# Loading and rounding the two resident input-projection blocks in four contraction quarters interleaved with the modulation blocks

A Trainium2 kernel in raw Bass, reviewed for correctness before it was run.

## The reference

~~~python
import jax, jax.numpy as jnp
from jax import lax
import numpy as np
D_MODEL = 1024
BATCH = 1
SEQ = 256
DEPTH = 1
GRID_W = 64
CTX_LEN = 256
EPS = 1e-6
GROUP_DIM = 64
CONV_GROUPS = 4
CONV_W = CONV_GROUPS * GROUP_DIM
CONV_K = 3
SGU_GROUPS = 4
SGU_W = SGU_GROUPS * GROUP_DIM
CHUNK = 128
NA_HEADS = 8
NA_HEAD_DIM = GROUP_DIM
NA_W = NA_HEADS * NA_HEAD_DIM
NA_KH = 8
NA_KW = 16
MIX_W = CONV_W + SGU_W + NA_W
IN_W = 3 * CONV_W + 2 * SGU_W + 3 * NA_W
PEER_HEADS = 8
PEER_NKEYS = 128
PEER_N = PEER_NKEYS * PEER_NKEYS
PEER_DKEY = 256
PEER_TOPK = 16
TOKEN_BLOCK = 128
kernel_name = "hybrid_conv_sgu_natten_peer_dit"
def rmsnorm(x, g):
    xf = x.astype(jnp.float32)
    y = xf * lax.rsqrt(jnp.mean(xf * xf, axis=-1, keepdims=True) + EPS)
    return (y * g.astype(jnp.float32)).astype(x.dtype)
def group_rmsnorm(y, g, groups):
    shp = y.shape
    y = rmsnorm(y.reshape(*shp[:-1], groups, shp[-1] // groups), g.reshape(groups, -1))
    return y.reshape(shp)
def split_proj(p):
    a = p[..., :3 * CONV_W]
    s = p[..., 3 * CONV_W:3 * CONV_W + 2 * SGU_W]
    qkv = p[..., 3 * CONV_W + 2 * SGU_W:]
    return a, s, qkv
def to_heads(qkv):
    b, t, _ = qkv.shape
    q, k, v = jnp.split(qkv, 3, axis=-1)
    return (q.reshape(b, t, NA_HEADS, NA_HEAD_DIM), k.reshape(b, t, NA_HEADS, NA_HEAD_DIM),
            v.reshape(b, t, NA_HEADS, NA_HEAD_DIM))
def short_conv_mixer(p, w):
    gate_b, gate_c, xin = jnp.split(p, 3, axis=-1)
    z = jnp.pad(gate_c * xin, ((0, 0), (1, 1), (0, 0)))
    conv = z[:, :-2] * w[0] + z[:, 1:-1] * w[1] + z[:, 2:] * w[2]
    return gate_b * conv
def spatial_gating_mixer(p, w_s, b_s, g_v):
    b, t, _ = p.shape
    u, v = jnp.split(jax.nn.gelu(p), 2, axis=-1)
    v = group_rmsnorm(v, g_v, SGU_GROUPS)
    v = v.reshape(b, t // CHUNK, CHUNK, SGU_GROUPS, GROUP_DIM)
    mixed = jnp.einsum('gpq,bnqgc->bnpgc', w_s, v) + b_s.T[None, None, :, :, None]
    return u * mixed.reshape(b, t, SGU_W)
def neighbourhood_attention(q, k, v, kc, vc, rpb):
    b, t, h, dh = q.shape
    rows = t // GRID_W
    kh = min(NA_KH, rows)
    scale = dh ** -0.5
    qg = q.reshape(b, rows, GRID_W, h, dh)
    kg = k.reshape(b, rows, GRID_W, h, dh)
    vg = v.reshape(b, rows, GRID_W, h, dh)
    cols = jnp.arange(GRID_W)
    col_start = jnp.clip(cols - NA_KW // 2, 0, GRID_W - NA_KW)
    col_idx = col_start[:, None] + jnp.arange(NA_KW)[None, :]
    rpb_c = rpb[:, :, col_idx - cols[:, None] + (NA_KW - 1)]
    def row_step(r):
        rs = jnp.clip(r - kh // 2, 0, rows - kh)
        q_r = lax.dynamic_index_in_dim(qg, r, axis=1, keepdims=False)
        k_n = lax.dynamic_slice_in_dim(kg, rs, kh, axis=1)[:, :, col_idx]
        v_n = lax.dynamic_slice_in_dim(vg, rs, kh, axis=1)[:, :, col_idx]
        bias = rpb_c[:, rs + jnp.arange(kh) - r + (NA_KH - 1)]
        s_loc = jnp.einsum('bqhd,biqjhd->bhqij', q_r, k_n) * scale
        s_loc = s_loc + jnp.transpose(bias, (0, 2, 1, 3))[None]
        s_ctx = jnp.einsum('bqhd,bkhd->bhqk', q_r, kc) * scale
        s = jnp.concatenate([s_loc.reshape(b, h, GRID_W, kh * NA_KW), s_ctx], axis=-1)
        pr = jax.nn.softmax(s.astype(jnp.float32), axis=-1).astype(v.dtype)
        p_loc = pr[..., :kh * NA_KW].reshape(b, h, GRID_W, kh, NA_KW)
        p_ctx = pr[..., kh * NA_KW:]
        return (jnp.einsum('bhqij,biqjhd->bqhd', p_loc, v_n)
                + jnp.einsum('bhqk,bkhd->bqhd', p_ctx, vc))
    out = lax.map(row_step, jnp.arange(rows))
    return jnp.transpose(out, (1, 0, 2, 3, 4)).reshape(b, t, h * dh)
def context_attention(qc, kc, vc):
    s = jnp.einsum('bqhd,bkhd->bhqk', qc, kc) * (NA_HEAD_DIM ** -0.5)
    pr = jax.nn.softmax(s.astype(jnp.float32), axis=-1).astype(vc.dtype)
    return jnp.einsum('bhqk,bkhd->bqhd', pr, vc).reshape(qc.shape[0], qc.shape[1], NA_W)
def merge_heads(y_conv, y_sgu, y_na, out_norm_g, w_out):
    y = jnp.concatenate([y_conv, y_sgu, y_na], axis=-1)
    return group_rmsnorm(y, out_norm_g, MIX_W // GROUP_DIM) @ w_out
def peer_ffn(h, w_q, sub_keys, u_tab, v_tab):
    n, d = h.shape
    blocks = h.reshape(n // TOKEN_BLOCK, TOKEN_BLOCK, d)
    def block_step(hb):
        q = (hb @ w_q).reshape(TOKEN_BLOCK, PEER_HEADS, 2, PEER_DKEY // 2)
        s = jnp.einsum('thpd,hpkd->thpk', q, sub_keys).astype(jnp.float32)
        top_s, top_i = lax.top_k(s, PEER_TOPK)
        cand_s = (top_s[:, :, 0, :, None] + top_s[:, :, 1, None, :]).reshape(TOKEN_BLOCK, PEER_HEADS, -1)
        cand_i = (top_i[:, :, 0, :, None] * PEER_NKEYS + top_i[:, :, 1, None, :]).reshape(TOKEN_BLOCK, PEER_HEADS, -1)
        best_s, best_pos = lax.top_k(cand_s, PEER_TOPK)
        expert = jnp.take_along_axis(cand_i, best_pos, axis=-1)
        g = jax.nn.softmax(best_s, axis=-1)
        act = jax.nn.gelu(jnp.einsum('thkd,td->thk', u_tab[expert], hb))
        wgt = g.astype(act.dtype) * act
        return jnp.einsum('thk,thkd->td', wgt, v_tab[expert])
    return lax.map(block_step, blocks).reshape(n, d)
def setup_inputs(seed: int = 0) -> dict:
    key = jax.random.key(seed)
    ks = jax.random.split(key, 21)
    D = D_MODEL
    def nrm(k, shape, s):
        return jax.random.normal(k, shape, jnp.float32) * s
    return {
        "x": nrm(ks[0], (BATCH, SEQ, D), 1.0),
        "c": nrm(ks[1], (BATCH, D), 1.0),
        "ctx": nrm(ks[2], (BATCH, CTX_LEN, D), 1.0),
        "c_ctx": nrm(ks[3], (D,), 1.0),
        "ada_w": nrm(ks[4], (DEPTH, D, 6 * D), 0.5 * D ** -0.5),
        "ada_b": nrm(ks[5], (DEPTH, 6 * D), 0.02),
        "norm1_g": 1.0 + nrm(ks[6], (DEPTH, D), 0.05),
        "w_in": nrm(ks[7], (DEPTH, D, IN_W), D ** -0.5),
        "conv_w": nrm(ks[8], (DEPTH, CONV_K, CONV_W), CONV_K ** -0.5),
        "sgu_w": nrm(ks[9], (DEPTH, SGU_GROUPS, CHUNK, CHUNK), CHUNK ** -0.5),
        "sgu_b": 1.0 + nrm(ks[10], (DEPTH, SGU_GROUPS, CHUNK), 0.1),
        "sgu_norm_g": 1.0 + nrm(ks[11], (DEPTH, SGU_W), 0.05),
        "na_rpb": nrm(ks[12], (DEPTH, NA_HEADS, 2 * NA_KH - 1, 2 * NA_KW - 1), 0.2),
        "out_norm_g": 1.0 + nrm(ks[13], (DEPTH, MIX_W), 0.05),
        "w_out": nrm(ks[14], (DEPTH, MIX_W, D), MIX_W ** -0.5),
        "norm2_g": 1.0 + nrm(ks[15], (DEPTH, D), 0.05),
        "peer_wq": nrm(ks[16], (DEPTH, D, PEER_HEADS * PEER_DKEY), D ** -0.5),
        "peer_subkeys": nrm(ks[17], (DEPTH, PEER_HEADS, 2, PEER_NKEYS, PEER_DKEY // 2), (PEER_DKEY // 2) ** -0.5),
        "peer_u": nrm(ks[18], (DEPTH, PEER_N, D), D ** -0.5),
        "peer_v": nrm(ks[19], (DEPTH, PEER_N, D), 0.5),
        "final_norm_g": 1.0 + nrm(ks[20], (D,), 0.05),
    }
def reference(x, c, ctx, c_ctx, ada_w, ada_b, norm1_g, w_in, conv_w, sgu_w, sgu_b, sgu_norm_g,
              na_rpb, out_norm_g, w_out, norm2_g, peer_wq, peer_subkeys, peer_u, peer_v,
              final_norm_g):
    b, t, d = x.shape
    xc = ctx
    for l in range(DEPTH):
        last = l == DEPTH - 1
        sh1, sc1, g1, sh2, sc2, g2 = jnp.split((jax.nn.silu(c) @ ada_w[l] + ada_b[l])[:, None, :], 6, axis=-1)
        csh1, csc1, cg1, csh2, csc2, cg2 = jnp.split(jax.nn.silu(c_ctx) @ ada_w[l] + ada_b[l], 6, axis=-1)
        h = rmsnorm(x, norm1_g[l]) * (1.0 + sc1) + sh1
        hc = rmsnorm(xc, norm1_g[l]) * (1.0 + csc1) + csh1
        a_l, s_l, qkv_l = split_proj(h @ w_in[l])
        a_c, s_c, qkv_c = split_proj(hc @ w_in[l])
        q, k, v = to_heads(qkv_l)
        qc, kc, vc = to_heads(qkv_c)
        y = merge_heads(short_conv_mixer(a_l, conv_w[l]),
                        spatial_gating_mixer(s_l, sgu_w[l], sgu_b[l], sgu_norm_g[l]),
                        neighbourhood_attention(q, k, v, kc, vc, na_rpb[l]),
                        out_norm_g[l], w_out[l])
        x = x + g1 * y
        h2 = rmsnorm(x, norm2_g[l]) * (1.0 + sc2) + sh2
        if last:
            x = x + g2 * peer_ffn(h2.reshape(-1, d), peer_wq[l], peer_subkeys[l], peer_u[l], peer_v[l]).reshape(x.shape)
        else:
            yc = merge_heads(short_conv_mixer(a_c, conv_w[l]),
                             spatial_gating_mixer(s_c, sgu_w[l], sgu_b[l], sgu_norm_g[l]),
                             context_attention(qc, kc, vc),
                             out_norm_g[l], w_out[l])
            xc = xc + cg1 * yc
            hc2 = rmsnorm(xc, norm2_g[l]) * (1.0 + csc2) + csh2
            f = peer_ffn(jnp.concatenate([h2.reshape(-1, d), hc2.reshape(-1, d)], axis=0),
                         peer_wq[l], peer_subkeys[l], peer_u[l], peer_v[l])
            n_lat = b * t
            x = x + g2 * f[:n_lat].reshape(x.shape)
            xc = xc + cg2 * f[n_lat:].reshape(xc.shape)
    return rmsnorm(x, final_norm_g)
_drawn_inputs = setup_inputs
def setup_inputs(seed=0):
    import zlib
    import numpy as np
    out = dict(_drawn_inputs(seed))
    spreads = {}
    factors = {'sgu_b': 4.66, 'sgu_norm_g': 6.662, 'na_rpb': 4.662, 'out_norm_g': 2.932, 'norm2_g': 2.743}
    for name, (base, spread) in spreads.items():
        noise = np.random.default_rng([zlib.crc32(name.encode()), seed]).standard_normal(out[name].shape)
        drawn = base * np.exp(spread * noise) if base else spread * noise
        out[name] = __import__('jax').numpy.asarray(drawn.astype(out[name].dtype))
    for name, factor in factors.items():
        out[name] = (out[name] * factor).astype(out[name].dtype)
    return out
~~~

## The kernel before

This version passed the check below.

Parts that the change does not touch are left out, as marked.

~~~python
from contextlib import ExitStack
import concourse.bass as bass
from concourse import mybir
F32 = mybir.dt.float32
F32R = mybir.dt.float32r
U32 = mybir.dt.uint32
ALU = mybir.AluOpType
ACT = mybir.ActivationFunctionType
AX = mybir.AxisListType
P = 128
D = 1024
KD = D // P
T = 256
TB = T // P
CTX = 256
KEYS = T + CTX
HEADS, HD = 8, 64
CONV_T = 2
SGU_G = 4
EPS = 1e-6
PH = 8
NK = 128
TOPK = 16
LISTS = 2 * PH
BLK = 256
RING = 4
SIDE = 2
NEG = -1.0e30
LOWEST = -3.0e38
SLOTS = 8
BANKS = 4
CHUNKS = NK
GT = 4
SUB = 32
SUBS = 3
ND = T - SUB * SUBS
ND1 = ND - P
ROWS = PH // 4 * TOPK
DOTS = SUBS * ROWS
GROUPS = ND // GT
MERGE = CHUNKS - GROUPS
A_AT = 8192
SCRATCH = (24576 - A_AT) // ND
EXP_AT = 56
TURN_AT = 72
EARLY = 32
GATHER = 4
WIDE_GATHER = 8
LATE = GROUPS - 1
OUT_BANKS = ((4, 3), (5, 3), (6, 2))
assert A_AT + CHUNKS * ND <= 28672 and EXP_AT < TURN_AT < MERGE
COL_C = 0
COL_ADA_B = COL_C + 2 * KD
COL_N1 = COL_ADA_B + 6 * KD
COL_N2 = COL_N1 + KD
COL_OG = COL_N2 + KD
COL_CONV = COL_OG + KD
COLS = COL_CONV + 3 * CONV_T
SH1, SC1, G1, SH2, SC2, G2 = range(6)
W_IN_BLOCKS = 11
OWN = (("w_in", 4), ("w_in", 3))
ASIDE = ("ada", 4 * G2)
def schedule():
    steps = [("x_squares", 0)]
    behind = []
    splits = []
    def ada(b):
        steps.append(("ada", b))
        behind.append(b)
    def turn():
        if behind:
            b = behind.pop(0)
            steps.append(("spread" if b // 4 == G2 else "column", b))
    for i in range(4):
        ada(4 * SC1 + i)
        if i == 0:
            steps.append(("stat1", 0))
        if i == 1:
            steps.append(("in_part", 0))
        ada(4 * SH1 + i)
        turn()
        turn()
        if i == 0:
            steps += [("split", n) for n in range(len(OWN))]
        steps.append(("scaled_h", i))
        if i >= 2:
            steps.append(("in_part", i - 1))
    steps += [("split", len(OWN)), ("in_part", 3)]
    later = [4 * s + b for s in (G1, SH2, SC2) for b in range(4)]
    for b in (4, 3, 1, 2, 0, 5, 6, 7, 8, 9, 10):
        steps.append(("w_in", b))
        splits.append(("w_in", b))
        if b == 3:
            steps.append(("ctx_squares", 0))
        if b == 4:
            steps.append(("split", len(OWN) + 1))
        elif b != 3 and len(splits) + 1 < W_IN_BLOCKS:
            steps.append(("split", len(splits) + 1))
        turn()
        turn()
        if b == 0:
            steps.append(("gating", 0))
        if b == 9:
            steps += [("squares", 0), ("squares", 1)]
        if b in (7, 8):
            ada(later.pop(0))
        if b not in (3, 4, 10):
            ada(later.pop(0))
        if b == 2:
            steps.append(("stat1", 1))
        if b == 0:
            steps.append(("context", 0))
        if b == 9:
            steps += [("group", 0), ("group", 1)] + [("quarter", q) for q in range(4)]
# ... lines 115 to 147 left out
    for b in range(PH):
        steps.append(("w_q", b))
        turn()
        if b == 0:
            steps.append(("split", q0 + 3))
        if b == 0:
            steps.append(("keys", 0))
        if b == 0:
            steps.append(("split", q0 + 4))
        elif b >= 3 and b < 6:
            steps.append(("split", q0 + b + 2))
        if b >= 2:
            steps.append(("keys", b - 1))
        if b == 3:
            steps += [("rows_turned", n) for n in range(2)]
        if b in (4, 5):
            ada(4 * G2 + b - 2)
    turn()
    steps.append(("keys", PH - 1))
    return steps, splits
def blocks_of(steps):
    out = []
    for kind, b in steps:
        if kind == "w_out":
            out += [("w_out", n) for n in range(4)]
        elif kind in ("ada", "w_in", "w_q"):
            out.append((kind, b))
    out = [b for b in out if b not in OWN]
    for n, b in enumerate(OWN):
        out.insert(2 + n, b)
    waiting = [("ada", 4 * G2 + 1)]
    out = [b for b in out if b not in waiting and b != ASIDE]
    out_first = out.index(("w_out", 0))
    early = out[:out_first]
    side = [("ada", 4 * s + b) for s in (G1, SH2, SC2) for b in range(4)][:10]
    first_side = early.index(side[0]) - RING + 0.5
    asked = {}
    for n, b in enumerate(early):
        mine = [m for m in early[:n] if m not in OWN and (m in side) == (b in side)]
        depth = SIDE if b in side else RING
        if b in OWN or len(mine) < depth:
            asked[b] = first_side if b in side else -1
        else:
            asked[b] = early.index(mine[-depth])
    early = sorted(early, key=lambda b: asked[b])
    out = early + out[out_first:]
    at = out.index(("w_q", RING - 1)) + 1
    out[at:at] = waiting
    out.insert(out.index(("w_q", 0)), ASIDE)
    first = out.index(("w_q", 0))
    second = [b for b in out[first:] if b not in waiting]
    return out, [[b for b in out if b not in second + side and b not in OWN and b != ASIDE], second, side]
LAST_TWO = (4 * SC2 + 2, 4 * SC2 + 3)
def row_slot(n):
    return n % GATHER if n < EARLY else (n - EARLY) % WIDE_GATHER
def row_pace(n):
    before_gates = DOTS - LATE
    if n < EARLY:
        return 10 + 6 * n // 5
    if n < before_gates:
        return row_pace(EARLY - 1) + (3 * (n - EARLY) + 3) // 2
    if n < before_gates + WIDE_GATHER:
        return row_pace(before_gates - 1) + n - before_gates + 1
    return None
def row_fill(n):
    return sum(row_slot(m) == row_slot(n) for m in range(n + 1))
def bank_uses(steps):
# ... lines 215 to 218 left out
    def ring(name, banks=(0, 1, 2, 3)):
        put(name, banks[turn[0] % len(banks)])
        turn[0] += 1
    sections = {SC1: 4, SH1: 5, G1: 6, SH2: 7, SC2: 6}
    for kind, n in steps:
        if kind == "stat1":
# ... lines 225 to 246 left out
        elif kind == "score_pair":
            for e in range(2):
                put(("scores", 2 * n + e), (4, 2)[n % 2] + e)
        elif kind == "turned_pair":
            for e in range(2):
# ... lines 252 to 256 left out
            put((kind, n), (2, 3, 0, 3)[n])
        elif kind == "out_part":
            if n in (0, 2):
                for m in (n, n + 1):
                    put(("w_out", m), 4 + m)
        elif kind == "w_out":
            pass
        elif kind == "stat2":
            put((kind, 0), 0)
        elif kind == "x1_turned":
            for j in range(4):
                put((kind, j), (1, 2, 3, 7)[j])
        elif kind in ("squares", "split", "weight_rest", "context", "ctx_squares", "yn", "yn_round", "yn_rest", "quarter", "scores", "scaled_h", "x_squares"):
            pass
        elif kind == "keys":
            put((kind, n), 4 + n % 4)
        elif kind == "ada" and n in (4 * G2, 4 * G2 + 1):
            put((kind, n), 4 + n % 2)
        elif kind == "ada" and n in LAST_TWO:
            put((kind, n), n % 2)
        else:
            if (kind, n) == ("w_q", 0):
                turn[0] = 0
            ring((kind, n))
    return place, used
def build(nc, x_t, ctx_t, cols, rows, sgu_gain, final_gain, constants, sgu_wt, bias_mask, ada_w, w_in,
# ... lines 283 to 285 left out
    place, used = bank_uses(steps)
    ring_of = {block: n for ring in rings for n, block in enumerate(ring)}
    sources = {"ada": ada_w, "w_in": w_in, "w_out": w_out, "w_q": w_q}
    v_rows = peer_v.rearrange("(a b) d -> a b d", b=NK)
    q0 = splits.index(("w_q", 0))
    def whole(n):
        return sum(kind != "w_out" for kind, _ in splits[:n + 1])
    def last_read(block_name):
        kind, b = block_name
        if kind == "w_in":
            return ("w_in", b, 1 if b >= 7 else 0)
        return ("w_out", 3) if kind == "w_out" else block_name
    with ExitStack() as stack:
        def sbuf(name, shape, dtype=F32):
            return stack.enter_context(nc.sbuf_tensor(name, shape, dtype))
        def sem(name):
            return stack.enter_context(nc.semaphore(name))
        bank = [stack.enter_context(nc.psum_tensor(f"bank{b}", [P, 512], F32)) for b in range(8)]
        with ExitStack() as views:
            def view(name, size, dtype=F32R):
                return views.enter_context(nc.sbuf_tensor(name, [P, size], dtype))
# ... lines 307 to 320 left out
        A = sbuf("A", [P, 32768])
# ... lines 322 to 329 left out
        H = part(KD * KEYS).rearrange("p (k t) -> p k t", k=KD)
        H_lo = h_low[:, :].rearrange("p (k t) -> p k t", k=KD)
        C0 = part(KD * CTX).rearrange("p (k t) -> p k t", k=KD)
        YR = part(KD * T).rearrange("p (k t) -> p k t", k=KD)
        YS = part(KD * T).rearrange("p (k t) -> p k t", k=KD)
        cv_at = at[0]
        CV = part(6 * T).rearrange("p (k t) -> p k t", k=6)
        Z = part(CONV_T * (T + 2)).rearrange("p (k t) -> p k t", k=CONV_T)
        SU = part(2 * T).rearrange("p (k t) -> p k t", k=2)
        SV = part(TB * BLK).rearrange("p (b c) -> p b c", b=TB)
        Q = part(4 * T).rearrange("p (k t) -> p k t", k=4)
        K = part(4 * KEYS).rearrange("p (k t) -> p k t", k=4)
        V = part(4 * 512).rearrange("p (c n) -> p c n", c=4)
        PR = part(3 * KEYS).rearrange("p (b n) -> p b n", b=3)
        PT = part(3 * KEYS).rearrange("p (b c n) -> p b c n", b=3, c=4)
# ... lines 345 to 348 left out
        SVS = PT[:, 0, :, :].rearrange("p c n -> p (c n)").rearrange("p (b c) -> p b c", b=TB)
        sgb_row = PR[0:1, 0:2, :]
        g2_row = A[0:1, 12288:12288 + D]
        WR = part(RING * KD * BLK, 24576).rearrange("p (s k n) -> p s k n", s=RING, k=KD)
# ... lines 353 to 357 left out
        SQ = part(KD * KEYS, 15364).rearrange("p (k t) -> p k t", k=KD)
        YN = A[:, 2048:4096].rearrange("p (k t) -> p k t", k=KD)
        H2 = A[:, 4096:6144].rearrange("p (k t) -> p k t", k=KD)
        SK = A[:, 6144:8192].rearrange("p (l n) -> p l n", l=LISTS)
        QP = A[:, 8192:12288].rearrange("p (l t) -> p l t", l=LISTS)
        S = A[:, 28672:32768].rearrange("p (b l n) -> p b l n", b=TB, l=LISTS)
        BIG = A[:, 24576:26624]
        PICK = A[:, 24576:25600]
# ... lines 366 to 380 left out
        BM = bias[:, :, :].rearrange("p s d -> p (s d)").rearrange("p (h b n) -> p h b n", h=HEADS, b=TB)
# ... lines 382 to 397 left out
        OT = A[:, A_AT:A_AT + KD * ND].rearrange("p (m t) -> p m t", t=ND)
# ... lines 399 to 440 left out
        eps = sbuf("eps", [P, 1])
        gms = sbuf("gms", [P, 3, TB * SGU_G])
        nmax = sbuf("nmax", [P, HEADS * TB])
        psum_ = sbuf("psum_", [P, HEADS * TB])
        pinv = sbuf("pinv", [P, HEADS * TB])
        top_v = sbuf("top_v", [P, TB, 2, TOPK])
        top_i = sbuf("top_i", [P, TB, 2, TOPK], U32)
        gsum = sbuf("gsum", [P, 2, TB * PH])
        fsum = sbuf("fsum", [P, 3, TB * 2])
        consts_in, x_in, ctx_in, cols_in, gating_in, bias_in, subkeys_in, g2_row_in = map(
            sem, ("consts_in", "x_in", "ctx_in", "cols_in", "gating_in", "bias_in", "subkeys_in", "g2_row_in"))
        own_split = sem("own_split")
        aside_full = sem("aside_full")
        own_full = [sem(f"own_full{n}") for n in range(len(OWN))]
        ring_full = [[sem(f"ring{r}_full{s}") for s in range((RING, RING, SIDE)[r])] for r in range(3)]
        bank_full = [sem(f"bank_full{b}") for b in range(8)]
        bank_free = [sem(f"bank_free{b}") for b in range(8)]
        dve_done = sem("dve_done")
        weight_rounded, weight_split, h_full, h_rounded, ctx_ready = map(
            sem, ("weight_rounded", "weight_split", "h_full", "h_rounded", "ctx_ready"))
        query_split = sem("query_split")
        quarter_rounded, quarter_split, first_quarter_split = map(
            sem, ("quarter_rounded", "quarter_split", "first_quarter_split"))
        yn_rounded, yn_split = sem("yn_rounded"), sem("yn_split")
        x_summed, ctx_squared, ctx_summed = map(sem, ("x_summed", "ctx_squared", "ctx_summed"))
        silu_zero, silu_ready, sq_ready, root_ready, h_ready, mrow_ready = map(
# ... lines 467 to 490 left out
        block = stack.enter_context(nc.Block())
        def opened(eng, name):
            b, use = place[name]
            if use:
                eng.wait_ge(bank_free[b], use)
            return bank[b]
        def full(eng, name):
            b, use = place[name]
            eng.wait_ge(bank_full[b], use + 1)
            return bank[b]
        def fill_sem(name):
            return bank_full[place[name][0]]
        def free_sem(name):
            return bank_free[place[name][0]]
        def which(block_name):
            return [block_name in ring for ring in rings].index(True)
        def raw(block_name):
            if block_name in OWN:
                return own[:, OWN.index(block_name)]
            if block_name == ASIDE:
                return aside
            r = which(block_name)
            return (WR, WR2, side_raw)[r][:, ring_of[block_name] % (RING, RING, SIDE)[r]]
        def low(block_name):
            if block_name in OWN:
                return own_lo[:, OWN.index(block_name)]
            return (WR_lo, WR2_lo)[which(block_name)][:, ring_of[block_name] % RING]
        def landed(eng, block_name):
            if block_name in OWN:
                eng.wait_ge(own_full[OWN.index(block_name)], 16)
            elif block_name == ASIDE:
                eng.wait_ge(aside_full, 16)
            else:
                n, r = ring_of[block_name], which(block_name)
                depth = (RING, RING, SIDE)[r]
                eng.wait_ge(ring_full[r][n % depth], 16 * (n // depth + 1))
        @block.sync
        def _(sp):
            sp.dma_start(colv[:, :], cols).then_inc(cols_in, 16)
            sp.dma_start(X1, x_t).then_inc(x_in, 16)
            sp.dma_start(con[:, :], constants).then_inc(consts_in, 16)
            for n, (matrix, b) in enumerate(blocks):
                if (matrix, b) in OWN:
                    sp.dma_start(raw((matrix, b)), sources[matrix][b]).then_inc(own_full[OWN.index((matrix, b))], 16)
                elif (matrix, b) == ASIDE:
                    old = place[("w_in", W_IN_BLOCKS - 1, 1)]
                    sp.wait_ge(bank_full[old[0]], old[1] + 1)
                    sp.dma_start(aside, sources[matrix][b]).then_inc(aside_full, 16)
                else:
                    slot, r = ring_of[(matrix, b)], which((matrix, b))
                    depth = (RING, RING, SIDE)[r]
                    if slot >= depth:
                        old = place[last_read(rings[r][slot - depth])]
                        sp.wait_ge(bank_full[old[0]], old[1] + 1)
                    elif r == 1:
                        old = place[("attend", 3)]
                        sp.wait_ge(bank_full[old[0]], old[1] + 1)
                    sp.dma_start(raw((matrix, b)), sources[matrix][b]).then_inc(ring_full[r][slot % depth], 16)
                if n == 2 * RING + 2:
                    sp.dma_start(C0, ctx_t).then_inc(ctx_in, 16)
                if n == 2 * RING + 4:
                    sp.dma_start(sgb_row, rows[:, 0:2 * KEYS].rearrange("a (e n) -> a e n", e=2)).then_inc(gating_in, 16)
                    sp.dma_start(sg_gain, sgu_gain).then_inc(gating_in, 16)
                    sp.dma_start(swt, sgu_wt).then_inc(gating_in, 16)
                if (matrix, b) == ("w_q", PH - 1):
                    old, use = place[("w_q", 2)]
                    sp.wait_ge(bank_full[old], use + 1)
# ... lines 558 to 600 left out
        def _(pe):
            def weights(block_name):
                landed(pe, block_name)
                return raw(block_name)
            def split_weights(block_name):
                n = splits.index(block_name)
                if n < q0 + 3:
                    pe.wait_ge(weight_split, whole(n) - len(OWN))
                else:
                    pe.wait_ge(query_split, n - q0 - 2)
# ... lines 611 to 618 left out
            def contract(o, lhs, rhs, ready=None):
# ... lines 620 to 623 left out
                return mm
            def ada(b):
                o = opened(pe, ("ada", b))
                w = weights(("ada", b))
                for k in range(KD):
                    q = slice(32 * (k % 4), 32 * (k % 4) + 32)
                    mm = pe.matmul(o[q, 0:BLK], csil[:, k, :], w[:, k, :], start=(k < 4), stop=(k >= 4),
                                   tile_position=(0, 32 * (k % 4)))
                mm.then_inc(fill_sem(("ada", b)), 1)
            ada_blocks = [b for kind, b in steps if kind == "ada"]
            def column(b):
# ... lines 635 to 686 left out
            def in_part(i):
                (tokens_hi, tokens_lo), (dims_hi, dims_lo) = ((weight_hi[n], low(b)) for n, b in enumerate(OWN))
                pe.wait_ge(own_split, len(OWN) * (i + 1))
                o = [opened(pe, b + (0,)) if i == 0 else bank[place[b + (0,)][0]] for b in OWN]
                for k in (2 * i, 2 * i + 1):
# ... lines 692 to 725 left out
            def score_pair(j):
# ... lines 727 to 734 left out
                for e in range(2):
                    pp = slice(HD * e, HD * e + HD)
                    pe.matmul(o[e][:, :], Q[pp, hp, tb * P:(tb + 1) * P], K[pp, hp, :], start=False, stop=True,
                              skip_group_check=True).then_inc(fill_sem(("scores", 2 * j + e)), 1)
            def turned_pair(j):
                for v in (2 * j, 2 * j + 1):
# ... lines 741 to 841 left out
            for kind, n in steps:
                if kind == "stat1":
# ... lines 844 to 846 left out
                    pe.matmul(o[:, 0:T], ones, SQ[:, 0, n * T:(n + 1) * T], start=True, stop=True)\
                      .then_inc(fill_sem((kind, n)), 1)
                elif kind == "ada":
                    if n == 4 * SC1:
                        pe.wait_ge(silu_ready, 1)
                    ada(n)
                elif kind == "column":
                    column(n)
# ... lines 855 to 858 left out
                elif (kind, n) in OWN:
                    pass
                elif kind == "w_in":
                    in_projection(n)
                elif kind == "gating":
                    gating()
                elif kind == "score_pair":
                    score_pair(n)
                elif kind == "turned_pair":
                    turned_pair(n)
                elif kind == "attend_pair":
                    attend_pair(n)
                elif kind in ("squares", "split", "weight_rest", "context", "ctx_squares", "yn", "yn_round", "yn_rest", "quarter", "scores", "scaled_h",
                              "x_squares"):
                    pass
                elif kind == "group":
                    group_sums(n)
                elif kind == "out_part":
                    out_part(n)
                elif kind == "w_out":
                    out_projection()
                elif kind == "stat2":
                    second_stat()
                elif kind == "x1_turned":
                    turned_x1()
# ... lines 884 to 993 left out
        def _(act):
# ... lines 995 to 998 left out
            act.wait_ge(eps_ready, 1)
            def round_h(part, of=range(KD)):
                for k in of:
                    act.wait_ge(h_full, KD * part + k + 1)
                    act.activation(h_hi[part][:, k, :], H[:, k, part * T:(part + 1) * T], ACT.Copy)\
                       .then_inc(h_rounded, 1)
            def projection(b):
                for half in range(2 if b >= 7 else 1):
# ... lines 1007 to 1013 left out
                    elif b in (5, 6):
                        ins = act.activation(Q[:, 2 * (b - 5):2 * (b - 5) + 2, :], two, ACT.Copy, scale=HD ** -0.5)
                    elif b in (7, 8):
                        ins = act.activation(K[:, 2 * (b - 7) + half, :], o[:, :], ACT.Copy)
                    elif b in (9, 10):
                        ins = act.activation(V[:, 2 * half:2 * half + 2, (b - 9) * BLK:(b - 8) * BLK], two, ACT.Copy)
                    else:
                        ins = act.activation(CV[:, 2 * b:2 * b + 2, :], two, ACT.Copy)
                    ins.then_inc(free_sem(name), 1)
                act.wait_ge(free_sem(name), place[name][1] + 1)
                act.sem_inc(proj_ready, 1)
                if b == 4:
                    act.activation(SVS, SV, ACT.Square).then_inc(sv_ready, 1)
                if b == 3:
                    act.wait_ge(gms_ready, 1)
                    act.activation(gms[:, 1, :], gms[:, 0, :], ACT.Sqrt, bias=eps[:, :], scale=1.0 / HD)\
                       .then_inc(svroot_ready, 1)
            def round_h2(k):
                act.wait_ge(h2_ready, k + 1)
                act.activation(h2_hi[:, k, :], H2[:, k, :], ACT.Copy).then_inc(h2_hi_ready, 1)
            ada_seen = 0
            for kind, n in steps:
                if kind == "split":
                    block_name = splits[n]
                    if hi_free[n]:
                        name = hi_free[n]
                        full(act, last_read(name) if name in splits else name)
                    landed(act, block_name)
                    act.activation(weight_hi[n], raw(block_name), ACT.Copy).then_inc(weight_rounded, 1)
                elif kind == "x_squares":
                    act.wait_ge(x_in, 16)
                    act.activation(SQ[:, :, 0:T], X1, ACT.Square).then_inc(sq_ready, 1)
                elif kind == "scaled_h":
                    round_h(0, (2 * n, 2 * n + 1))
                elif kind == "quarter":
                    name, kk = ("w_out", n // 4), slice(n % 4 * 2, n % 4 * 2 + 2)
                    if n % 4 == 0:
                        free = hi_free[splits.index(name)]
                        if free:
                            full(act, last_read(free))
                        landed(act, name)
                    act.activation(weight_hi[splits.index(name)][:, kk, :], raw(name)[:, kk, :],
                                   ACT.Copy).then_inc(quarter_rounded, 1)
                elif kind == "yn_round" or kind == "yn":
                    for k in (n,) if kind == "yn_round" else (2 * n, 2 * n + 1):
                        act.wait_ge(yn_ready, k + 1)
                        act.activation(yn_hi[:, k, :], YN[:, k, :], ACT.Copy).then_inc(yn_rounded, 1)
                elif kind == "ctx_squares":
                    act.wait_ge(ctx_in, 16)
                    act.activation(SQ[:, :, T:KEYS], C0, ACT.Square).then_inc(ctx_squared, 1)
# ... lines 1064 to 1069 left out
                elif kind == "ada":
                    o = full(act, (kind, n))
                    act.activation(mrow[:, ada_seen % 2, :], o[:, 0:BLK], ACT.Copy).then_inc(mrow_ready, 1)
                    ada_seen += 1
                    act.wait_ge(mrow_ready, ada_seen)
# ... lines 1075 to 1121 left out
                elif kind == "rows_turned":
                    o = full(act, (kind, n))
                    act.activation(turned_tokens[:, n * 512:(n + 1) * 512], o[:, :], ACT.Copy).then_inc(rows_copied, 1)
                    act.wait_ge(rows_copied, n + 1)
                    act.sem_inc(free_sem((kind, n)), 1)
# ... lines 1127 to 1132 left out
                elif kind == "keys":
                    o = full(act, (kind, n))
                    act.activation(S[:, :, 2 * n:2 * n + 2, :].rearrange("p b l n -> p b (l n)"),
                                   o[:, :].rearrange("p (b n) -> p b n", b=TB), ACT.Copy).then_inc(keys_ready, 1)
                    act.wait_ge(keys_ready, n + 1)
                    act.sem_inc(free_sem((kind, n)), 1)
# ... lines 1139 to 1205 left out
            for tb in range(TB):
# ... lines 1207 to 1211 left out
                act.activation(fsum[:, 2, tb:tb + 1], fsum[:, 1, tb:tb + 1], ACT.Sqrt, bias=eps[:, :], scale=1.0 / D)\
                   .then_inc(froot_ready, 1)
        def quarter_rest(eng, n):
            name, kk = ("w_out", n // 4), slice(n % 4 * 2, n % 4 * 2 + 2)
            slot = ring_of[name] % RING
            eng.wait_ge(quarter_rounded, n + 1)
            eng.tensor_tensor(WR_lo[:, slot, kk, :], WR[:, slot, kk, :],
                              weight_hi[splits.index(name)][:, kk, :].bitcast(F32), ALU.subtract)\
               .then_inc(first_quarter_split if n < 4 else quarter_split, 1)
        @block.vector
        def _(dve):
# ... lines 1223 to 1238 left out
            def modulation_part(b):
                s, kk = b // 4, slice(2 * (b % 4), 2 * (b % 4) + 2)
                c = 4 * (b % 4)
                o = full(dve, ("mod_part", b))
                bb = colv[:, COL_ADA_B + s * KD:COL_ADA_B + (s + 1) * KD][:, kk].unsqueeze(2).broadcast_to([P, 2, 2])
                link(dve.tensor_tensor(mod[:, s, kk, :], o[:, c:c + 4].rearrange("p (k v) -> p k v", v=2), bb, ALU.add))
                dve.sem_inc(free_sem(("mod_part", b)), 1)
                if s == SC1:
                    link(dve.scalar_tensor_tensor(gain1[:, kk, :], mod[:, SC1, kk, :], 1.0,
                                                  colv[:, COL_N1:COL_N1 + KD][:, kk].unsqueeze(2)
                                                  .broadcast_to([P, 2, 2]), ALU.add, ALU.mult))
            def scale_one(part, k):
                h = H[:, k, part * T:(part + 1) * T]
                dve.tensor_scalar(h, h, gain1[:, k, part:part + 1], mod[:, SH1, k, part:part + 1], ALU.mult,
                                  ALU.add).then_inc(h_full, 1)
            def scale_context():
                for k in range(KD):
                    scale_one(1, k)
                    if k:
                        rest_of_h(1, k - 1)
                rest_of_h(1, KD - 1)
            def scale_two(i):
                kk = slice(2 * i, 2 * i + 2)
                for k in (2 * i, 2 * i + 1):
                    scale_one(0, k)
                dve.wait_ge(weight_rounded, len(OWN))
                for n, b in enumerate(OWN):
                    dve.tensor_tensor(low(b)[:, kk, :], raw(b)[:, kk, :], weight_hi[n][:, kk, :].bitcast(F32),
                                      ALU.subtract).then_inc(own_split, 1)
                for k in (2 * i, 2 * i + 1):
                    rest_of_h(0, k)
            def rest_of_h(part, k):
                tt = slice(part * T, (part + 1) * T)
                dve.wait_ge(h_rounded, KD * part + k + 1)
                dve.tensor_tensor(H_lo[:, k, tt], H[:, k, tt], h_hi[part][:, k, :].bitcast(F32), ALU.subtract)\
                   .then_inc((h_ready, ctx_ready)[part], 1)
            def group_reciprocal(j):
                dve.wait_ge(yroot_ready, j + 1)
# ... lines 1277 to 1283 left out
            def softmax(j):
                for u in (2 * j, 2 * j + 1):
                    o = full(dve, ("scores", u))
                    dve.tensor_reduce(nmax[:, u:u + 1], o[:, :], AX.X, ALU.max, negate=True).then_inc(nmax_ready, 1)
                for v in (2 * j, 2 * j + 1):
                    dve.wait_ge(exp_ready, v + 1)
                    dve.sem_inc(free_sem(("scores", v)), 1)
                    link(dve.reciprocal(pinv[:, v:v + 1], psum_[:, v:v + 1]))
                    dve.tensor_scalar(probs[v % 4], probs[v % 4], pinv[:, v:v + 1], None, ALU.mult)\
                       .then_inc(prob_ready, 1)
            def attended(j):
                o = full(dve, ("attend", j))
                link(dve.tensor_copy(YR[:, 4 + j, :], o[:, 0:T]))
                dve.sem_inc(free_sem(("attend", j)), 1)
                if j % 2:
                    dve.sem_inc(yr_ready, 1)
            def weight_rest(n):
                dve.wait_ge(weight_rounded, whole(n))
                dve.tensor_tensor(low(splits[n]), raw(splits[n]),
                                  weight_hi[n].bitcast(F32), ALU.subtract).then_inc(weight_split, 1)
            pairs = [(e, l) for e in range(2) for l in range(2)]
            steps_done = [0]
            def choose(tb, h, beside):
                def made(ins):
                    ins.then_inc(topk_step, 1)
                    steps_done[0] += 1
                def then(k):
                    beside(k)
                    dve.wait_ge(topk_step, steps_done[0])
                best = [tb * PH + h + e for e in range(2)]
                lists = [S[:, tb, 2 * (h + e) + l, :] for e, l in pairs]
                for n, (e, l) in enumerate(pairs):
                    last = dve.max(top_v[:, e, l, 0:8], lists[n])
                made(last)
                then(1)
                for n, (e, l) in enumerate(pairs):
                    dve.max_index(top_i[:, e, l, 0:8], top_v[:, e, l, 0:8], lists[n])
                    last = dve.match_replace(LS2[:, e, l, :], top_v[:, e, l, 0:8], lists[n], LOWEST)
# ... lines 1322 to 1404 left out
            for kind, n in steps:
# ... lines 1406 to 1494 left out
                elif kind == "stat2":
# ... lines 1496 to 1498 left out
                    LAG = 3
# ... lines 1500 to 1637 left out
        def _(pool):
            pool.wait_ge(ctx_squared, 1)
            for n, rows_left in enumerate((4, 2, 1)):
                if n:
                    pool.wait_ge(ctx_summed, n)
                pool.tensor_tensor(SQ[:, 0:rows_left, T:KEYS], SQ[:, 0:rows_left, T:KEYS],
                                   SQ[:, rows_left:2 * rows_left, T:KEYS], ALU.add).then_inc(ctx_summed, 1)
            for n in range(4, 16):
                quarter_rest(pool, n)
            for b in range(3):
                pool.wait_ge(x1s_ready, b + 1)
                pool.tensor_tensor(YS[:, 2 * b, :], YS[:, 2 * b, :], YS[:, 2 * b + 1, :], ALU.add).then_inc(x1s_added, 1)
            for n in range(q0 + 3, q0 + PH):
                slot = ring_of[splits[n]] % RING
                pool.wait_ge(weight_rounded, whole(n))
                pool.tensor_tensor(WR2_lo[:, slot], WR2[:, slot], weight_hi[n].bitcast(F32), ALU.subtract)\
                    .then_inc(query_split, 1)
            def gather(n):
                s, c, slot = n % DOTS // ROWS, n % ROWS, row_slot(n)
                before = [m for m in range(n) if row_slot(m) == slot]
                if before:
                    pool.wait_ge(row_used, before[-1] + 1)
                if row_pace(n):
                    pool.wait_ge(a_made, row_pace(n))
                pool.indirect_dma_start(gathered[slot], None, peer_u if n < DOTS else peer_v,
                                        bass.IndirectOffsetOnAxis(ap=row_expert[:, s, c:c + 1], axis=0))\
                    .then_inc(row_full[slot], 16)
            pool.wait_ge(a_made, 1)
            pool.memset(A3[:, MERGE:SCRATCH, :], 1.0).then_inc(ones_made, 1)
            for q in range(4):
                pool.wait_ge(expert_ready, q + 1)
                for s in range(SUBS):
                    pool.dma_start(row_expert[q * SUB:(q + 1) * SUB, s, :],
                                   expert[ND1 + s * SUB:ND1 + (s + 1) * SUB, q * ROWS:(q + 1) * ROWS])\
                        .then_inc(expert_in[s], 16)
            pool.wait_ge(rows_laid, 16 * 4 * SUBS)
            for n in range(EARLY):
                if n % ROWS == 0:
                    pool.wait_ge(expert_in[n // ROWS], 16 * 4)
                gather(n)
            pool.wait_ge(scratch_free, 1)
            pool.memset(A3[:, SCRATCH:CHUNKS, :], 1.0).then_inc(ones_made, 1)
            for n in range(EARLY, DOTS):
                if n % ROWS == 0:
                    pool.wait_ge(expert_in[n // ROWS], 16 * 4)
                gather(n)
            pool.wait_ge(choice_ready, TB)
            for s in range(SUBS):
                for q in range(4):
# ... lines 1687 to 1701 left out
def kernel(**inputs):
# ... lines 1703 to 1720 left out
    constants = np.concatenate([np.eye(P), np.ones((P, P)), np.kron(np.eye(2), np.ones((HD, HD))),
                                np.tile(np.arange(P), (P, 1)), np.tile(pick[:, 0:1], (1, P)), pick[:, 0:2],
# ... lines 1723 to 1749 left out
    args = [nc.dram_tensor(k, v.shape, mybir.dt.from_np(v.dtype), kind="ExternalInput").ap()
            for k, v in arrays.items()]
    result = nc.dram_tensor("out_x", (T, D), F32, kind="ExternalOutput").ap()
# ... lines 1753 to 1756 left out
~~~

## The change

The two `w_in` blocks used by the early input projection are consumed two contraction chunks at a time. They are therefore now fetched and rounded in the same four pieces instead of as two whole blocks. Each quarter's pair of DMAs is queued right behind the modulation blocks its stage needs. ScalarE rounds that quarter in a new `own_quarter` step, and VectorE waits only for that quarter before forming the low parts. The aim is to get the first modulation blocks on chip sooner and to start the projection without waiting for 2 MiB of weights.

~~~diff
--- before.py
+++ after.py
@@ -79,11 +79,9 @@
             steps.append(("in_part", 0))
         ada(4 * SH1 + i)
         turn()
         turn()
-        if i == 0:
-            steps += [("split", n) for n in range(len(OWN))]
-        steps.append(("scaled_h", i))
+        steps += [("own_quarter", i), ("scaled_h", i)]
         if i >= 2:
             steps.append(("in_part", i - 1))
     steps += [("split", len(OWN)), ("in_part", 3)]
     later = [4 * s + b for s in (G1, SH2, SC2) for b in range(4)]
@@ -172,32 +170,32 @@
             out += [("w_out", n) for n in range(4)]
         elif kind in ("ada", "w_in", "w_q"):
             out.append((kind, b))
     out = [b for b in out if b not in OWN]
-    for n, b in enumerate(OWN):
-        out.insert(2 + n, b)
     waiting = [("ada", 4 * G2 + 1)]
     out = [b for b in out if b not in waiting and b != ASIDE]
     out_first = out.index(("w_out", 0))
     early = out[:out_first]
     side = [("ada", 4 * s + b) for s in (G1, SH2, SC2) for b in range(4)][:10]
     first_side = early.index(side[0]) - RING + 0.5
     asked = {}
     for n, b in enumerate(early):
-        mine = [m for m in early[:n] if m not in OWN and (m in side) == (b in side)]
+        mine = [m for m in early[:n] if (m in side) == (b in side)]
         depth = SIDE if b in side else RING
-        if b in OWN or len(mine) < depth:
+        if len(mine) < depth:
             asked[b] = first_side if b in side else -1
         else:
             asked[b] = early.index(mine[-depth])
     early = sorted(early, key=lambda b: asked[b])
     out = early + out[out_first:]
     at = out.index(("w_q", RING - 1)) + 1
     out[at:at] = waiting
     out.insert(out.index(("w_q", 0)), ASIDE)
+    for i in range(4):
+        out.insert(out.index(("ada", 4 * SH1 + i)) + 1, ("own", i))
     first = out.index(("w_q", 0))
     second = [b for b in out[first:] if b not in waiting]
-    return out, [[b for b in out if b not in second + side and b not in OWN and b != ASIDE], second, side]
+    return out, [[b for b in out if b not in second + side and b[0] != "own" and b != ASIDE], second, side]
 LAST_TWO = (4 * SC2 + 2, 4 * SC2 + 3)
 def row_slot(n):
     return n % GATHER if n < EARLY else (n - EARLY) % WIDE_GATHER
 def row_pace(n):
@@ -265,9 +263,9 @@
             put((kind, 0), 0)
         elif kind == "x1_turned":
             for j in range(4):
                 put((kind, j), (1, 2, 3, 7)[j])
-        elif kind in ("squares", "split", "weight_rest", "context", "ctx_squares", "yn", "yn_round", "yn_rest", "quarter", "scores", "scaled_h", "x_squares"):
+        elif kind in ("squares", "split", "own_quarter", "weight_rest", "context", "ctx_squares", "yn", "yn_round", "yn_rest", "quarter", "scores", "scaled_h", "x_squares"):
             pass
         elif kind == "keys":
             put((kind, n), 4 + n % 4)
         elif kind == "ada" and n in (4 * G2, 4 * G2 + 1):
@@ -449,10 +447,10 @@
         fsum = sbuf("fsum", [P, 3, TB * 2])
         consts_in, x_in, ctx_in, cols_in, gating_in, bias_in, subkeys_in, g2_row_in = map(
             sem, ("consts_in", "x_in", "ctx_in", "cols_in", "gating_in", "bias_in", "subkeys_in", "g2_row_in"))
         own_split = sem("own_split")
-        aside_full = sem("aside_full")
-        own_full = [sem(f"own_full{n}") for n in range(len(OWN))]
+        aside_full, own_rounded = sem("aside_full"), sem("own_rounded")
+        own_full = [sem(f"own_full{i}") for i in range(4)]
         ring_full = [[sem(f"ring{r}_full{s}") for s in range((RING, RING, SIDE)[r])] for r in range(3)]
         bank_full = [sem(f"bank_full{b}") for b in range(8)]
         bank_free = [sem(f"bank_free{b}") for b in range(8)]
         dve_done = sem("dve_done")
@@ -515,11 +513,9 @@
             if block_name in OWN:
                 return own_lo[:, OWN.index(block_name)]
             return (WR_lo, WR2_lo)[which(block_name)][:, ring_of[block_name] % RING]
         def landed(eng, block_name):
-            if block_name in OWN:
-                eng.wait_ge(own_full[OWN.index(block_name)], 16)
-            elif block_name == ASIDE:
+            if block_name == ASIDE:
                 eng.wait_ge(aside_full, 16)
             else:
                 n, r = ring_of[block_name], which(block_name)
                 depth = (RING, RING, SIDE)[r]
@@ -529,10 +525,12 @@
             sp.dma_start(colv[:, :], cols).then_inc(cols_in, 16)
             sp.dma_start(X1, x_t).then_inc(x_in, 16)
             sp.dma_start(con[:, :], constants).then_inc(consts_in, 16)
             for n, (matrix, b) in enumerate(blocks):
-                if (matrix, b) in OWN:
-                    sp.dma_start(raw((matrix, b)), sources[matrix][b]).then_inc(own_full[OWN.index((matrix, b))], 16)
+                if matrix == "own":
+                    kk = slice(2 * b, 2 * b + 2)
+                    for m, (of, at) in enumerate(OWN):
+                        sp.dma_start(own[:, m, kk, :], sources[of][at][:, kk, :]).then_inc(own_full[b], 16)
                 elif (matrix, b) == ASIDE:
                     old = place[("w_in", W_IN_BLOCKS - 1, 1)]
                     sp.wait_ge(bank_full[old[0]], old[1] + 1)
                     sp.dma_start(aside, sources[matrix][b]).then_inc(aside_full, 16)
@@ -867,9 +865,9 @@
                 elif kind == "turned_pair":
                     turned_pair(n)
                 elif kind == "attend_pair":
                     attend_pair(n)
-                elif kind in ("squares", "split", "weight_rest", "context", "ctx_squares", "yn", "yn_round", "yn_rest", "quarter", "scores", "scaled_h",
+                elif kind in ("squares", "split", "own_quarter", "weight_rest", "context", "ctx_squares", "yn", "yn_round", "yn_rest", "quarter", "scores", "scaled_h",
                               "x_squares"):
                     pass
                 elif kind == "group":
                     group_sums(n)
@@ -1032,9 +1030,14 @@
                 act.wait_ge(h2_ready, k + 1)
                 act.activation(h2_hi[:, k, :], H2[:, k, :], ACT.Copy).then_inc(h2_hi_ready, 1)
             ada_seen = 0
             for kind, n in steps:
-                if kind == "split":
+                if kind == "own_quarter":
+                    kk = slice(2 * n, 2 * n + 2)
+                    act.wait_ge(own_full[n], 16 * len(OWN))
+                    for m in range(len(OWN)):
+                        act.activation(weight_hi[m][:, kk, :], own[:, m, kk, :], ACT.Copy).then_inc(own_rounded, 1)
+                elif kind == "split":
                     block_name = splits[n]
                     if hi_free[n]:
                         name = hi_free[n]
                         full(act, last_read(name) if name in splits else name)
@@ -1260,9 +1263,9 @@
             def scale_two(i):
                 kk = slice(2 * i, 2 * i + 2)
                 for k in (2 * i, 2 * i + 1):
                     scale_one(0, k)
-                dve.wait_ge(weight_rounded, len(OWN))
+                dve.wait_ge(own_rounded, len(OWN) * (i + 1))
                 for n, b in enumerate(OWN):
                     dve.tensor_tensor(low(b)[:, kk, :], raw(b)[:, kk, :], weight_hi[n][:, kk, :].bitcast(F32),
                                       ALU.subtract).then_inc(own_split, 1)
                 for k in (2 * i, 2 * i + 1):
@@ -1297,9 +1300,9 @@
                 dve.sem_inc(free_sem(("attend", j)), 1)
                 if j % 2:
                     dve.sem_inc(yr_ready, 1)
             def weight_rest(n):
-                dve.wait_ge(weight_rounded, whole(n))
+                dve.wait_ge(weight_rounded, whole(n) - len(OWN))
                 dve.tensor_tensor(low(splits[n]), raw(splits[n]),
                                   weight_hi[n].bitcast(F32), ALU.subtract).then_inc(weight_split, 1)
             pairs = [(e, l) for e in range(2) for l in range(2)]
             steps_done = [0]
@@ -1648,9 +1651,9 @@
                 pool.wait_ge(x1s_ready, b + 1)
                 pool.tensor_tensor(YS[:, 2 * b, :], YS[:, 2 * b, :], YS[:, 2 * b + 1, :], ALU.add).then_inc(x1s_added, 1)
             for n in range(q0 + 3, q0 + PH):
                 slot = ring_of[splits[n]] % RING
-                pool.wait_ge(weight_rounded, whole(n))
+                pool.wait_ge(weight_rounded, whole(n) - len(OWN))
                 pool.tensor_tensor(WR2_lo[:, slot], WR2[:, slot], weight_hi[n].bitcast(F32), ALU.subtract)\
                     .then_inc(query_split, 1)
             def gather(n):
                 s, c, slot = n % DOTS // ROWS, n % ROWS, row_slot(n)
~~~

## The check

The check is the build for the chip, then a run in the instruction-level simulator with its race detector on. The run must end, and the outputs must be finite and agree with the reference within bounds. The ways it can end:

A. it passes
B. a data race: two accesses to the same memory (SBUF, PSUM or DRAM) that nothing orders, a PSUM bank conflict among them
C. a semaphore race: a wait that different increments can meet, or an increment or clear that is not ordered with a wait and can change what the wait sees
D. deadlock or hang: instructions wait on each other for ever, whether the build finds the cycle, the simulator stops, or the run times out
E. NaN or inf turns up in an output or on the way
F. wrong values: finite, but they differ from the reference by more than the check allows
G. a read of memory that was never written or still holds another tile's data, or an access out of bounds
H. the build refuses the kernel: no space, an operand or instruction that the hardware rules do not allow, or a check of the builder such as low-precision accumulation
I. the chip stops the program with an error

## The review, before the run

**Quarter loads.** `own_full[b]` receives two DMA completions of 16. ScalarE waits `16 * len(OWN)` = 32, the full total, so no partial arrival can satisfy it. Each quarter has its own semaphore. The source slice `sources[of][at][:, kk, :]` matches `own[:, m, kk, :]`, since the whole-block copy already used the same three-dimensional shape. `at` becomes local to the sync function, which is harmless unless omitted lines of that function use the outer `at`.

**Rounding and split.** `splits` starts with `w_in` 4 and 3, the order of `OWN`, so `weight_hi[m]` is the right destination. ScalarE adds 2 to `own_rounded` per quarter, giving 2, 4, 6, 8. VectorE waits `len(OWN) * (i + 1)`, the same values. VectorE's reads of `own` are ordered after the DMA through ScalarE. TensorE's `in_part(i)` still waits `own_split` at 2(i+1), which follows both the rounding and the subtraction.

**Shifted counts.** `weight_rounded` loses its first two increments. `weight_rest(2)` now waits 3 − 2 = 1, and GpSimd's waits drop by 2 in the same way. TensorE's `weight_split` and `query_split` thresholds already excluded OWN. A leftover wait in the old units would ask for a count two too high, and one on the last count would hang. Every visible use is converted.

**Dropped `hi_free` check.** The old split steps tested `hi_free[0]` and `hi_free[1]`. The first quarter sits at the same point in ScalarE's order, after the `stat1` 0 step. These are the first splits, so no earlier split can own the buffers.

**Queue order.** Without OWN in `early`, indices from 2 on fall by two and `first_side` moves from 7.5 to 5.5. The relative order of all ring and side blocks is unchanged. The head becomes SC1_0, SH1_0, own0, SC1_1, SH1_1, own1, SC1_2, SH1_2, own2, SC1_3, SH1_3, own3, `w_in` 1. Ring membership excludes `"own"`, so slots and reuse waits are as before.

**Deadlock.**
- own0 and own1 go out before the sync queue first blocks.
- own2 is behind waits for TensorE's SC1_0 and SH1_0.
- own3 is behind SC1_1 and SH1_1. SH1_1 follows `in_part(0)`, which needs only own0.
- `in_part(2)` needs own2 and `in_part(3)` needs own3, and both are issued by then.
- Within a stage, ScalarE does `own_quarter` before `scaled_h`. VectorE emits `h_full` before waiting `own_rounded` and waits `h_rounded` afterwards, so there is no cycle.

**Position-based loads (least trusted).** `n == 2 * RING + 2` and `n == 2 * RING + 4` still count blocks, but the list changed.
- At n = 10, the context load now follows SH1_3 (sync waited on SH1_1) instead of `w_in` 1 (waited on SC1_2).
- At n = 12, the gating loads follow `w_in` 1 (waited on SC1_2) instead of G1_0, which sat behind `w_in` 2's wait on SH1_2.
- By the `part` sizes, with X1 first, C0 is columns 6144–8191 and PR starts at 20484. SQ ends at 19460, so neither touches the squares.
- All the waits involved fall after `stat1` 0 and `in_part(0)`, so little ordering is lost.
- `sg_gain` and `swt` are defined out of view. An alias there with an early temporary that nothing orders before the load would be a race.

**Step kinds.** `own_quarter` is added to the ignore lists of `bank_uses` and TensorE, and it is handled first in ScalarE's chain. VectorE's chain is mostly hidden, but it already passes over many kinds. No remaining code calls `landed` with an OWN block.

**Numerics and space.** The same values are rounded and subtracted, only in slices. Three more semaphores are added and no SBUF. No PSUM bank assignment changes, because `own_quarter` places nothing.

Chances: A 88%, B 4%, C 1%, D 3%, E 0.5%, F 1%, G 0.5%, H 1.5%, I 0.5%.

Forecast: A

## The result

The version passed the check.

## An earlier try

An earlier version of this change failed with a semaphore race:

~~~text
SemaphoreRace: Activation (I-4228) waits for semaphore $111 own_full0 >= 16, which can be met by SP (I-57) (incremented it to 16) and also by SP (I-67) (incremented it to 48): on hardware the wait may pass after either.
~~~

From that version to this one:

~~~diff
--- before.py
+++ after.py
@@ -443,19 +443,19 @@
         pinv = sbuf("pinv", [P, HEADS * TB])
         top_v = sbuf("top_v", [P, TB, 2, TOPK])
         top_i = sbuf("top_i", [P, TB, 2, TOPK], U32)
         gsum = sbuf("gsum", [P, 2, TB * PH])
         fsum = sbuf("fsum", [P, 3, TB * 2])
         consts_in, x_in, ctx_in, cols_in, gating_in, bias_in, subkeys_in, g2_row_in = map(
             sem, ("consts_in", "x_in", "ctx_in", "cols_in", "gating_in", "bias_in", "subkeys_in", "g2_row_in"))
         own_split = sem("own_split")
         aside_full, own_rounded = sem("aside_full"), sem("own_rounded")
-        own_full = [sem(f"own_full{n}") for n in range(len(OWN))]
+        own_full = [sem(f"own_full{i}") for i in range(4)]
         ring_full = [[sem(f"ring{r}_full{s}") for s in range((RING, RING, SIDE)[r])] for r in range(3)]
         bank_full = [sem(f"bank_full{b}") for b in range(8)]
         bank_free = [sem(f"bank_free{b}") for b in range(8)]
         dve_done = sem("dve_done")
         weight_rounded, weight_split, h_full, h_rounded, ctx_ready = map(
             sem, ("weight_rounded", "weight_split", "h_full", "h_rounded", "ctx_ready"))
         query_split = sem("query_split")
         quarter_rounded, quarter_split, first_quarter_split = map(
             sem, ("quarter_rounded", "quarter_split", "first_quarter_split"))
@@ -508,36 +508,34 @@
             if block_name == ASIDE:
                 return aside
             r = which(block_name)
             return (WR, WR2, side_raw)[r][:, ring_of[block_name] % (RING, RING, SIDE)[r]]
         def low(block_name):
             if block_name in OWN:
                 return own_lo[:, OWN.index(block_name)]
             return (WR_lo, WR2_lo)[which(block_name)][:, ring_of[block_name] % RING]
         def landed(eng, block_name):
-            if block_name in OWN:
-                eng.wait_ge(own_full[OWN.index(block_name)], 16)
-            elif block_name == ASIDE:
+            if block_name == ASIDE:
                 eng.wait_ge(aside_full, 16)
             else:
                 n, r = ring_of[block_name], which(block_name)
                 depth = (RING, RING, SIDE)[r]
                 eng.wait_ge(ring_full[r][n % depth], 16 * (n // depth + 1))
         @block.sync
         def _(sp):
             sp.dma_start(colv[:, :], cols).then_inc(cols_in, 16)
             sp.dma_start(X1, x_t).then_inc(x_in, 16)
             sp.dma_start(con[:, :], constants).then_inc(consts_in, 16)
             for n, (matrix, b) in enumerate(blocks):
                 if matrix == "own":
                     kk = slice(2 * b, 2 * b + 2)
                     for m, (of, at) in enumerate(OWN):
-                        sp.dma_start(own[:, m, kk, :], sources[of][at][:, kk, :]).then_inc(own_full[m], 16)
+                        sp.dma_start(own[:, m, kk, :], sources[of][at][:, kk, :]).then_inc(own_full[b], 16)
                 elif (matrix, b) == ASIDE:
                     old = place[("w_in", W_IN_BLOCKS - 1, 1)]
                     sp.wait_ge(bank_full[old[0]], old[1] + 1)
                     sp.dma_start(aside, sources[matrix][b]).then_inc(aside_full, 16)
                 else:
                     slot, r = ring_of[(matrix, b)], which((matrix, b))
                     depth = (RING, RING, SIDE)[r]
                     if slot >= depth:
                         old = place[last_read(rings[r][slot - depth])]
@@ -1029,20 +1027,20 @@
                     act.activation(gms[:, 1, :], gms[:, 0, :], ACT.Sqrt, bias=eps[:, :], scale=1.0 / HD)\
                        .then_inc(svroot_ready, 1)
             def round_h2(k):
                 act.wait_ge(h2_ready, k + 1)
                 act.activation(h2_hi[:, k, :], H2[:, k, :], ACT.Copy).then_inc(h2_hi_ready, 1)
             ada_seen = 0
             for kind, n in steps:
                 if kind == "own_quarter":
                     kk = slice(2 * n, 2 * n + 2)
+                    act.wait_ge(own_full[n], 16 * len(OWN))
                     for m in range(len(OWN)):
-                        act.wait_ge(own_full[m], 16 * (n + 1))
                         act.activation(weight_hi[m][:, kk, :], own[:, m, kk, :], ACT.Copy).then_inc(own_rounded, 1)
                 elif kind == "split":
                     block_name = splits[n]
                     if hi_free[n]:
                         name = hi_free[n]
                         full(act, last_read(name) if name in splits else name)
                     landed(act, block_name)
                     act.activation(weight_hi[n], raw(block_name), ACT.Copy).then_inc(weight_rounded, 1)
                 elif kind == "x_squares":
~~~

## Which parts matter

Each of these was run through the same check:

- the change without its part at lines 1264 to 1652 (from `dve.wait_ge(weight_rounded, len(OWN))`) of the kernel before: deadlocked ("DeadlockException: Deadlock detected! / simulate(): machine quiescent with 23 timeline(s) still parked — deadlock: /   core 0 I-382: parked on SemWait { wait: SyncWait { sync_type: semaphore, id: 108, ant_name: Some("own_split"), wait_mode: sem_ge_imm, wait_value: Some(2), wait_reg: None }, receive_overhead_ns: 12 }")

## Why

**Quarter loads: one semaphore per quarter, waited at its full total.** SP issues two DMAs per quarter, both with `.then_inc(own_full[b], 16)`. ScalarE waits once, with `act.wait_ge(own_full[n], 16 * len(OWN))`, which is 32. Nothing else in the printed code increments that semaphore, so 32 is reached only when both DMAs have finished. One set of increments can meet the wait.

The earlier try decides this point. It kept one semaphore per block, `own_full[m]`, and all four quarters of that block incremented it: 16, 32, 48, 64. ScalarE waited `16 * (n + 1)`.

The detector stopped at `own_full0 >= 16`, which SP I-57 (to 16) could meet and SP I-67 (to 48) could also meet. By count, I-57 is the first DMA on that semaphore and I-67 the third.

The Trainium skill's page "DMA: Bandwidth & Descriptors" gives the reason. A DMA's 16 counts arrive separately from up to 16 engines, so a later DMA on the same semaphore can supply counts that the earlier one still owes. ScalarE could then round bytes of quarter 0 that had not arrived. Between the two versions the number of semaphores, their index and the wait changed, and so did `landed`, which lost its OWN branch.

**VectorE's wait on the rounding.** ScalarE raises `own_rounded` to 2, 4, 6, 8, and VectorE waits `len(OWN) * (i + 1)`, the same values. The run that left out the part from line 1264 shows what this line prevents.

There VectorE's `scale_two(0)` still waits `weight_rounded` at 2. In the printed code that semaphore is now raised only by ScalarE's `split` steps, and the first of those comes after `("scaled_h", 3)`. Each engine's place in code order is as follows:

- VectorE is held in `scale_two(0)`, before the subtractions that raise `own_split`.
- TensorE, after `("ada", 4*SC1 + 1)`, is held in `in_part(0)` at `own_split` >= 2. This is the wait the tool reports.
- ScalarE cannot pass its `ada` step for SH1 block 1, which TensorE issues only after `in_part(0)`. It therefore never reaches a `split`.

TensorE waits for VectorE, VectorE for ScalarE and ScalarE for TensorE. The tool text confirms the `own_split` wait; the other two links are read from the code.

**Shifted counts.** The first two increments of `weight_rounded` are gone. `weight_rest` and GpSimd therefore wait `whole(n) - len(OWN)`, so `weight_rest(2)` waits 3 − 2 = 1. Left unshifted, each wait would ask for a count two too high. GpSimd's last, for `q0 + 7`, would ask for two more than the visible code ever gives. The run with the part left out removed these edits together with the first one and stopped earlier, so their own effect is not run.

**Loads placed by position.** `n == 2 * RING + 2` and `n == 2 * RING + 4` now fall behind SH1 block 3 and `w_in` block 1. C0 and `sgb_row` do not overlap SQ by the visible sizes. The places of `sg_gain` and `swt` are in lines left out. The passing run reported no race there, but no run isolates this place.

**What is not settled.** No run tests the loss of the `hi_free` test for the first two blocks, the queue order or the two later count shifts separately. No timing is shown, so whether the change saves time is open.

## On a chip

The simulator pass shows ordering and values in the model but no timing on silicon. The code cuts two 1 MiB loads into eight of 256 KiB, and the Trainium skill's page "DMA: Bandwidth & Descriptors" advises at least 1 MiB per DMA for bandwidth, so the gain would have to be measured. No chip run is shown.

## The review in hindsight

The forecast was right. The step that decided it was the first one: "ScalarE waits `16 * len(OWN)` = 32, the full total, so no partial arrival can satisfy it. Each quarter has its own semaphore." That is the main difference between this version and the try that failed with a semaphore race.

The second step that counted was matching `own_rounded` 2, 4, 6, 8 against VectorE's waits. The run that left this edit out, together with the two count shifts, deadlocked at the `own_split` wait that, by the code, depends on this place.

The review ranked the loads placed by position as the place of least trust and gave B 4% against C 1%. The earlier try had failed at the quarter semaphore. In the version under review that place was already changed, and the review closed it by its count and by each quarter having its own semaphore, so a low C was right for the code it read. Its note that an unshifted wait would ask for a count two too high, and that one on the last count would hang, fits the visible code, but no run tested it alone.

## What to carry to other kernels

When one DMA is cut into several, give each piece that is waited for separately its own semaphore, and wait for the sum of everything that increments it. Waiting for only part of the total, such as 16, 32 or 48 of 64, on a semaphore shared by several DMAs that can be in flight together is a race, because a later DMA's counts can stand in for an earlier one's. When increments move from an old semaphore to a new one, list every wait on the old one. A wait left behind can close a cycle through engines that look unrelated, as the deadlock at `own_split` shows.
